# A change to a kernel

A Trainium2 kernel in raw Bass. Each change is traced through the code before it is run; then its result is given, and at the end why.

## The inputs

From the reference program:

~~~python
D_MODEL = 1024
BATCH = 1
SEQ = 256
DEPTH = 2
MEM_LEN = 256
BRANCH_W = D_MODEL
NH_M = 4
DV_M = BRANCH_W // NH_M
DQK_M = DV_M // 2
MLSTM_CHUNK = 64
CONV_K = 4
SGU_GROUPS = 4
SGU_CHUNK = 128
D_SGU = BRANCH_W
NH_X = 4
DH_X = BRANCH_W // NH_X
N_BRANCH = 3
DFF = 256 * ((8 * D_MODEL // 3 + 255) // 256)
N_NORMS = 7
EPS = 1e-6
NEG_INIT = -1e30
W_IN_SIZES = (2 * NH_M * DQK_M, NH_M * DV_M, NH_M * DV_M, NH_M, NH_M, D_SGU, D_SGU, NH_X * DH_X, N_BRANCH * BRANCH_W)
W_IN_COLS = sum(W_IN_SIZES)
GRID_W = 64
CTX_LEN = 256
NORM_EPS = 1e-6
FFN_DIM = 4 * D_MODEL
HEAD_DIM = 64
RWKV_DIM = D_MODEL // 2
RWKV_HEADS = RWKV_DIM // HEAD_DIM
DECAY_LORA = 64
AAA_LORA = 64
GATE_LORA = 128
RWKV_COLS = 3 * RWKV_DIM + DECAY_LORA + AAA_LORA + GATE_LORA
RWKV_GN_EPS = 64e-5
DIFF_V = 2 * HEAD_DIM
DIFF_HEADS = (D_MODEL // 2) // DIFF_V
DIFF_QK = DIFF_HEADS * 2 * HEAD_DIM
DIFF_COLS = 2 * DIFF_QK + DIFF_HEADS * DIFF_V
HYB_IN = RWKV_COLS + DIFF_COLS
Q_BLOCK = 128
def setup_inputs(seed=0):
    out = dict(first_inputs(seed))
    for name, value in second_inputs(seed + 1).items():
        if name != "x":
            out[name + "_2"] = value
    return out
def setup_inputs(seed=0):
    import zlib
    import numpy as np
    out = dict(_drawn_inputs(seed))
    spreads = {}
    factors = {'b_i': 8.0, 'norm_f_g_2': 3.006}
    for name, (base, spread) in spreads.items():
        noise = np.random.default_rng([zlib.crc32(name.encode()), seed]).standard_normal(out[name].shape)
        drawn = base * np.exp(spread * noise) if base else spread * noise
        out[name] = jnp.asarray(drawn.astype(out[name].dtype))
    for name, factor in factors.items():
        out[name] = (out[name] * factor).astype(out[name].dtype)
    return out
~~~

## The kernel

This version passes the check below. Parts that the changes do not touch are left out, as marked.

~~~python
import itertools
import math
from contextlib import ExitStack
import concourse.bass as bass
import numpy as np
from concourse import mybir
F32 = mybir.dt.float32
F32R = mybir.dt.float32r
ALU = mybir.AluOpType
ACT = mybir.ActivationFunctionType
AX = mybir.AxisListType.X
P = 128
D = 1024
KD = D // P
SEQ = 256
NT = SEQ // P
DEPTH = 2
EPS = 1e-6
BANK = 512
UNITS = 4
UNIT = KD * BANK // UNITS
# ... lines 22 to 28 stand in the diff
        self.steps_done = c.ctx.enter_context(c.nc.semaphore(name))
        self.turned = c.ctx.enter_context(c.nc.semaphore(name + "_turned"))
        self.hi_made = c.ctx.enter_context(c.nc.semaphore(name + "_hi_made"))
        self.steps = self.turns = 0
class Core:
    def __init__(self, nc, block, ctx):
        self.nc, self.block, self.ctx = nc, block, ctx
        self.steps_done = ctx.enter_context(nc.semaphore("steps_done"))
        self.steps = 0
        self.raw_arrived = [ctx.enter_context(nc.semaphore(f"raw_weights_arrived_{u}")) for u in range(UNITS)]
        self.hi_made = ctx.enter_context(nc.semaphore("weights_hi_made"))
        self.lo_made = ctx.enter_context(nc.semaphore("weights_lo_made"))
        self.pads_filled = ctx.enter_context(nc.semaphore("convolution_pads_filled"))
        self.taps_done = ctx.enter_context(nc.semaphore("convolution_taps_done"))
        self.input_transposed = ctx.enter_context(nc.semaphore("input_transposed"))
        self.input_hi_made = ctx.enter_context(nc.semaphore("input_hi_made"))
        self.multiplied = ctx.enter_context(nc.semaphore("units_multiplied"))
        self.taken_by_scalar = ctx.enter_context(nc.semaphore("products_taken_by_scalar"))
        self.taken_by_vector = ctx.enter_context(nc.semaphore("products_taken_by_vector"))
        self.params_arrived = ctx.enter_context(nc.semaphore("params_arrived"))
# ... lines 49 to 63 left out
        self.ps = ctx.enter_context(nc.psum_tensor("banks", [P, 8, BANK], F32))
# ... lines 65 to 67 left out
        self.diagonals_made = ctx.enter_context(nc.semaphore("gate_diagonals_made"))
        self.gates_multiplied = ctx.enter_context(nc.semaphore("gates_multiplied"))
        self.gates_spread = ctx.enter_context(nc.semaphore("gates_spread"))
        self.rows_multiplied = ctx.enter_context(nc.semaphore("rows_multiplied"))
# ... lines 72 to 74 left out
        self.mixed = ctx.enter_context(nc.semaphore("token_shifts_scaled"))
        self.mixings_done = 0
        self.pooled = [ctx.enter_context(nc.semaphore(f"scan_{n}_pooled")) for n in range(4)]
        self.tile = [Chain(self, f"tile_{t}_steps_done") for t in range(NT)]
        self.side = Chain(self, "side_steps_done")
        self.memory_arrived = ctx.enter_context(nc.semaphore("memory_arrived"))
        self.mixing_arrived = ctx.enter_context(nc.semaphore("mixing_weights_arrived"))
        self.mixing_ready = ctx.enter_context(nc.semaphore("mixing_weights_ready"))
# ... lines 83 to 92 stand in the diff
        self.units_split = self.half = 0
        self.ring, self.taps, self.roots = RING, 0, 0
        self.decays_spread = [ctx.enter_context(nc.semaphore(f"decays_{n}_spread")) for n in range(4)]
        self.root_tried = ctx.enter_context(nc.semaphore("root_tried"))
        self.skip_made = ctx.enter_context(nc.semaphore("skip_products_made"))
        self.steps_of_size = Chain(self, "step_sizes_steps_done")
    def sb(self, name, shape, dtype=F32):
        return self.ctx.enter_context(self.nc.sbuf_tensor(name, shape, dtype))
# ... lines 101 to 103 left out
        def _(pe):
            pe.wait_ge(self.steps_done, n)
        @self.block.vector
        def _(v):
            v.wait_ge(self.steps_done, n)
        @self.block.scalar
        def _(s):
            s.wait_ge(self.steps_done, n)
    def end_chains(self, chains=None):
        for chain in chains or self.chains:
            n = chain.steps
            @self.block.tensor
            def _(pe):
                pe.wait_ge(chain.steps_done, n)
            @self.block.vector
            def _(v):
                v.wait_ge(chain.steps_done, n)
            @self.block.scalar
            def _(s):
                s.wait_ge(chain.steps_done, n)
            @self.block.gpsimd
            def _(g):
                g.wait_ge(chain.steps_done, n)
    def load(self, dst, src):
        at = self.steps
        @self.block.gpsimd
        def _(pool):
            pool.wait_ge(self.steps_done, at)
            pool.dma_start(dst, src).then_inc(self.params_arrived, 16)
# ... lines 133 to 136 left out
        def _(pe):
            pe.wait_ge(self.params_arrived, n)
        @self.block.vector
        def _(v):
            v.wait_ge(self.params_arrived, n)
        @self.block.scalar
        def _(s):
            s.wait_ge(self.params_arrived, n)
        @self.block.gpsimd
        def _(g):
            g.wait_ge(self.params_arrived, n)
    def prime(self):
        @self.block.tensor
        def _(pe):
            pe.sem_inc(self.multiplied, 2)
        @self.block.scalar
        def _(s):
            s.sem_inc(self.taken_by_scalar, 2)
        @self.block.vector
        def _(v):
            v.sem_inc(self.taken_by_vector, 2)
            v.sem_inc(self.lo_made, UNITS)
    def split_input(self, x, hi, lo):
        at, made = self.steps, self.inputs_split
        pieces = [slice(k, k + KD // 4) for k in range(0, KD, KD // 4)]
# ... lines 162 to 179 left out
        def _(s):
            for u in range(2):
                self.hi_unit(s, u, c0, m0)
        @self.block.vector
        def _(v):
            for u in range(2):
                self.lo_unit(v, u, m0)
# ... lines 187 to 196 left out
        last = s.activation(self.w_hi[:, u % 2, :], self.raw[:, u, :], ACT.Copy)
# ... lines 198 to 202 left out
        last = v.tensor_tensor(self.w_lo[:, u % 2, :], self.raw[:, u, :], self.w_hi[:, u % 2, :].bitcast(F32),
                               ALU.subtract)
# ... lines 205 to 215 left out
        def _(sp):
            sp.wait_ge(self.lo_made, n + 1)
            sp.dma_start(raw, source).then_inc(self.raw_arrived[n % UNITS], 16)
# ... lines 219 to 244 left out
    def gemm(self, count, source, shape, product, take_scalar, take_vector, after_scalar=False,
             finish=None, more=False, hold=None, tiles_made=None):
        nc, at, g0 = self.nc, self.steps, self.taken
        ahead, left, h0 = self.units_ahead, self.left_to_empty, self.next_half
# ... lines 249 to 349 left out
        def _(pe):
            pe.wait_ge(self.taken_by_scalar, n)
            pe.wait_ge(self.taken_by_vector, n)
        @self.block.scalar
        def _(s):
            s.wait_ge(self.taken_by_scalar, n)
            s.wait_ge(self.taken_by_vector, n)
        @self.block.vector
        def _(v):
            v.wait_ge(self.taken_by_scalar, n)
            v.wait_ge(self.taken_by_vector, n)
        @self.block.gpsimd
        def _(g):
            g.wait_ge(self.taken_by_scalar, n)
            g.wait_ge(self.taken_by_vector, n)
    def gemm_token_major(self, tiles, count, source, width, take_scalar, take_vector, after_scalar=False,
                         more=False, hold=None, tiles_made=None):
# ... lines 367 to 380 left out
    def gemm_feature_major(self, tokens, count, source, take_scalar, take_vector, after_scalar=False,
                           finish=None, more=False, hold=None):
# ... lines 383 to 390 left out
    def gemm_rows(self, x, k_chunks, tiles, w_rows, staged):
        nc, at = self.nc, self.steps
# ... lines 393 to 398 left out
        def piece(k):
# ... lines 400 to 411 left out
        def _(pe):
            pe.wait_ge(self.steps_done, at)
            def multiply(chunk, first, last_chunk, halves):
                for u in range(UNITS):
# ... lines 416 to 420 left out
                    for n, t in order:
# ... lines 422 to 424 left out
                        for half in (range(2) if halves else (u % 2,)):
                            columns = slice(half * BANK, (half + 1) * BANK) if halves else slice(0, BANK)
# ... lines 427 to 478 left out
        ps = self.ps
# ... lines 480 to 493 left out
        ident, ps = self.ident, self.ps
# ... lines 495 to 531 left out
    def input_from(self, x, hi, lo, tiles):
        self.split_first_weights()
        at, t0, made, ident = self.steps, self.inputs_transposed, self.inputs_split, self.ident
        quads = [(t, k) for t in range(tiles) for k in range(0, KD, 4)]
        def place(buf, t, k):
# ... lines 537 to 565 left out
        def _(v):
            v.wait_ge(self.steps_done, self.steps)
            v.tensor_scalar(ss, ss, scale, eps, ALU.mult, ALU.add).then_inc(self.steps_done, 1)
        self.steps += 1
        @self.block.scalar
        def _(s):
            s.wait_ge(self.steps_done, self.steps)
            s.activation(ss, ss, ACT.Sqrt).then_inc(self.steps_done, 1)
        self.steps += 1
        @self.block.vector
        def _(v):
            v.wait_ge(self.steps_done, self.steps)
            v.reciprocal(ss, ss).then_inc(self.steps_done, 1)
# ... lines 579 to 598 left out
        def _(v):
            v.wait_ge(self.steps_done, self.steps)
            v.tensor_scalar(z, e, 2.0, None, ALU.add).then_inc(self.steps_done, 1)
        self.steps += 1
        @self.block.vector
        def _(v):
            v.wait_ge(self.steps_done, self.steps)
            v.reciprocal(z, z).then_inc(self.steps_done, 1)
        self.steps += 1
        @self.block.vector
        def _(v):
            v.wait_ge(self.steps_done, self.steps)
            v.tensor_tensor(z, z, e, ALU.mult).then_inc(self.steps_done, 1)
        self.steps += 1
        @self.block.vector
        def _(v):
            v.wait_ge(self.steps_done, self.steps)
            v.tensor_tensor(z2, z, z, ALU.mult).then_inc(self.steps_done, 1)
        self.steps += 1
        @self.block.vector
        def _(v):
            v.wait_ge(self.steps_done, self.steps)
            v.tensor_scalar(out, z2, 1.0 / 17, None, ALU.mult).then_inc(self.steps_done, 1)
# ... lines 622 to 629 left out
        def _(v):
            v.wait_ge(self.steps_done, self.steps)
            v.scalar_tensor_tensor(out, out, 1.0, z, ALU.add, ALU.mult).then_inc(self.steps_done, 1)
        self.steps += 1
        @self.block.vector
        def _(v):
            v.wait_ge(self.steps_done, self.steps)
            v.tensor_scalar(out, out, 2.0, None, ALU.mult).then_inc(self.steps_done, 1)
# ... lines 638 to 640 left out
        def _(s):
            s.wait_ge(self.steps_done, self.steps)
            s.activation(t1, x, ACT.Abs).then_inc(self.steps_done, 1)
        self.steps += 1
        @self.block.scalar
        def _(s):
            s.wait_ge(self.steps_done, self.steps)
            s.activation(t2, t1, ACT.Exp, scale=-1.0).then_inc(self.steps_done, 1)
# ... lines 649 to 651 left out
        def _(v):
            v.wait_ge(self.steps_done, self.steps)
            v.scalar_tensor_tensor(out, x, 0.0, out, ALU.max, ALU.add).then_inc(self.steps_done, 1)
# ... lines 655 to 663 left out
def column_chunks(w, first, width=BANK):
# ... lines 665 to 683 left out
    c.after = c.sb("mask_row_after_column", [P, NT, SEQ])
# ... lines 685 to 692 left out
    def _(s):
        s.wait_ge(c.steps_done, c.steps)
# ... lines 695 to 701 left out
    def _(pe):
        pe.wait_ge(c.steps_done, c.steps)
# ... lines 704 to 725 left out
        last = None
# ... lines 727 to 730 left out
        last = None
# ... lines 732 to 736 left out
    def __init__(self, c, place, banks, width=BANK):
        self.place = place
        self.scalar = [n for n in range(banks) if n % 2 == 0]
        self.vector = [n for n in range(banks) if n % 2 == 1]
        self.bank = lambda b: c.ps[:, b, 0:width]
# ... lines 742 to 749 left out
        self.pieces = pieces or [None] * len(units)
        self.multiplied = self.taken = None
        self.emitted, self.numbers, self.banks = False, {}, None
class Stream:
    def __init__(self, c, stretches):
        self.c = c
        self.todo = [(s, u) for s in stretches for u in range(len(s.units))]
# ... lines 757 to 764 left out
        first = c.units_split - self.split
# ... lines 766 to 797 left out
    def begin(self, stretch):
# ... lines 799 to 801 left out
        free = c.taken if stretch.whole else c.taken - 1
# ... lines 803 to 840 left out
class Slot:
    def __init__(self, c, n, buf):
        self.c, self.buf, self.fills = c, buf, 0
        self.arrived = c.ctx.enter_context(c.nc.semaphore(f"gain_{n}_arrived"))
# ... lines 845 to 853 left out
def token_units(w, first, width=BANK):
# ... lines 855 to 892 left out
def rows_stretch(c, hidden, k_chunks, w_rows):
# ... lines 894 to 899 left out
    def product(pe, banks, u, part, hi, lo):
        k, tokens, staged = ks[u], slice(part * P, (part + 1) * P), c.staged[:, stretch.numbers[u] % RING]
        for half in range(2) if u < full else (u % 2,):
            columns = slice(half * BANK, (half + 1) * BANK) if u < full else slice(0, BANK)
# ... lines 904 to 922 left out
    def _(s):
        s.wait_ge(ch.steps_done, ch.steps)
        s.activation(ss, ss, ACT.Sqrt, bias=c.eps[:, 0:1]).then_inc(ch.steps_done, 1)
# ... lines 926 to 928 left out
    def _(v):
        v.wait_ge(ch.steps_done, ch.steps)
        v.reciprocal(ss, ss).then_inc(ch.steps_done, 1)
# ... lines 932 to 951 left out
    first, second = c.tile
# ... lines 953 to 959 left out
    for t, ch in enumerate(c.tile):
# ... lines 961 to 968 left out
def normed_input(c, gain, x, stream, arrived=None):
    for t, ch in enumerate(c.tile):
# ... lines 971 to 979 left out
    for t, ch in enumerate(c.tile):
# ... lines 981 to 984 left out
            v.wait_ge(ch.steps_done, ch.steps)
            v.scalar_tensor_tensor(c.y[:, t, :], c.h[:, t, :], c.ss[:, t, 1:2], gain.buf, ALU.mult,
                                   ALU.mult).then_inc(ch.steps_done, 1)
# ... lines 988 to 994 stand in the diff
    def place(buf, q):
        return buf[:, 4 * q:4 * q + 4, t * P:(t + 1) * P]
    def bank(q):
        return c.ps[:, banks + q, :].rearrange("p (j t) -> p j t", t=P)
    for q in range(2):
        @c.block.tensor
        def _(pe):
            if q == 0:
                pe.wait_ge(ch.steps_done, ch.steps)
            for j in range(4):
                k = 4 * q + j
                src = y[q][:, j * P:(j + 1) * P] if isinstance(y, tuple) else y[:, k * P:(k + 1) * P]
                last = pe.transpose(bank(q)[:, j, :], src, c.ident[:, :])
            last.then_inc(ch.turned, 1)
        @c.block.scalar
        def _(s):
            s.wait_ge(ch.turned, ch.turns + q + 1)
            s.activation(place(hi, q), bank(q), ACT.Copy).then_inc(ch.hi_made, 1)
# ... lines 1013 to 1022 left out
    def _(v):
        v.wait_ge(ch.steps_done, ch.steps)
        v.tensor_scalar(z, e, 2.0, None, ALU.add).then_inc(ch.steps_done, 1)
    ch.steps += 1
    @ch.block.vector
    def _(v):
        v.wait_ge(ch.steps_done, ch.steps)
        v.reciprocal(z, z).then_inc(ch.steps_done, 1)
    ch.steps += 1
    @ch.block.vector
    def _(v):
        v.wait_ge(ch.steps_done, ch.steps)
        v.tensor_tensor(z, z, e, ALU.mult).then_inc(ch.steps_done, 1)
    ch.steps += 1
    @ch.block.vector
    def _(v):
        v.wait_ge(ch.steps_done, ch.steps)
        v.tensor_tensor(z2, z, z, ALU.mult).then_inc(ch.steps_done, 1)
# ... lines 1041 to 1043 left out
    def _(v):
        v.wait_ge(ch.steps_done, ch.steps)
        v.tensor_scalar(out, z2, 1.0 / 17, None, ALU.mult).then_inc(ch.steps_done, 1)
# ... lines 1047 to 1056 left out
    def _(v):
        v.wait_ge(ch.steps_done, ch.steps)
        v.scalar_tensor_tensor(out, out, 1.0, z, ALU.add, ALU.mult).then_inc(ch.steps_done, 1)
# ... lines 1060 to 1067 left out
    ch = c.side
# ... lines 1069 to 1085 left out
    def _(s):
        s.wait_ge(ch.steps_done, ch.steps)
        s.activation(t1, f, ACT.Abs).then_inc(ch.steps_done, 1)
    ch.steps += 1
    @ch.block.scalar
    def _(s):
        s.wait_ge(ch.steps_done, ch.steps)
        s.activation(t2, t1, ACT.Exp, scale=-1.0).then_inc(ch.steps_done, 1)
# ... lines 1094 to 1097 left out
    def _(v):
        v.wait_ge(ch.steps_done, ch.steps)
        v.tensor_scalar(t2, f, 0.0, None, ALU.min).then_inc(ch.steps_done, 1)
    ch.steps += 1
    @ch.block.vector
    def _(v):
        v.wait_ge(ch.steps_done, ch.steps)
        v.scalar_tensor_tensor(lf, lf, -2.0, t2, ALU.mult, ALU.add).then_inc(ch.steps_done, 1)
    ch.steps += 1
    yield
def convolved(c, qk_t, qk_pad, conv_w, conv_b):
    ch = c.side
    for tap in range(4):
        for first in (0, 4):
            @ch.block.vector
            def _(v):
                v.wait_ge(ch.steps_done, ch.steps)
                for k in range(first, first + 4):
                    src, weight = qk_pad[:, k, tap:tap + SEQ], conv_w[:, k, tap:tap + 1]
# ... lines 1117 to 1123 left out
    for first in (0, 2, 4, 6):
# ... lines 1125 to 1135 left out
    ch, ps, sm = c.side, c.ps, c.small
# ... lines 1137 to 1156 left out
    def bank(first, h, cut=SEQ):
        return ps[:, first + h // 2, h % 2 * SEQ:h % 2 * SEQ + cut]
    def four(first, cut=SEQ):
# ... lines 1160 to 1262 left out
        yield from group_norms(ch, [bank(6, h) for h in range(heads)], [y[:, h, :] for h in range(heads)], stats, mv,
                               rs, d2)
# ... lines 1265 to 1273 left out
    for first in range(0, n, 4):
# ... lines 1275 to 1299 left out
    def _(s):
        s.wait_ge(ch.steps_done, ch.steps)
        s.activation(rs, rs, ACT.Sqrt).then_inc(ch.steps_done, 1)
# ... lines 1303 to 1305 left out
    def _(v):
        v.wait_ge(ch.steps_done, ch.steps)
        v.reciprocal(rs, rs).then_inc(ch.steps_done, 1)
    ch.steps += 1
    for first in range(0, n, 4):
# ... lines 1311 to 1318 left out
def spatial_gating(c, u, v_tok, w_t, bias, gain, shift, stretch):
    groups, dg = 4, 256
    ch, ps, sm = c.side, c.ps, c.small
# ... lines 1322 to 1328 left out
    pieces = [v_tok[:, t, g * dg:(g + 1) * dg] for t in range(NT) for g in range(groups)]
# ... lines 1330 to 1366 left out
def memory_attention(c, q_t, k_t, v_tok, out, p, p_t, stretch):
    heads, dh = 4, 256
    scale = float(dh) ** -0.5
    ch, ps = c.side, c.ps
# ... lines 1371 to 1375 left out
    for t in range(NT):
# ... lines 1377 to 1424 left out
        def _(s):
            s.wait_ge(ch.steps_done, ch.steps)
            s.activation(p_t[:, 0:2, :], four(6)[:, 0:2, :], ACT.Copy).then_inc(ch.steps_done, 1)
# ... lines 1428 to 1452 left out
HIDDEN, ACTED = 0, 5632
QK_PAD, V_TOK, O_TOK, U_TOK, SV_TOK, XQ_T, GATES = 0, 2072, 4120, 6168, 8216, 10264, 12312
MORE_AT, LD_AT, X_AT, K_T, V_MEM = 16408, 20504, 22040, 26136, 28184
MOD_AT = ACTED + 2 * BANK
QK_T, R_AT, DI_AT, GAINS_AT, THIRD = 30232, 32280, 34328, 35352, 38424
CONTEXT, INPUT, PARAMS, WORK_AT = 18560, 20608, 24704, 28800
ARENA = 40576
def first_block(c, a):
    h, z = c.h, c.arena
    x_in, more_in = (tuple(cols(buf, n * KD * SEQ, KD, SEQ) for n in range(2)) for buf in c.inputs_at)
# ... lines 1463 to 1465 left out
    slots = [Slot(c, n, cols(z, GAINS_AT + n * D, D)) for n in range(3)]
# ... lines 1467 to 1471 left out
    v_tok, o_tok, u_tok, sv_tok = (cols(z, at, NT, D) for at in (V_TOK, O_TOK, U_TOK, SV_TOK))
    w_t, y_x = cols(z, V_TOK, 4, P), sv_tok
    xq_t, gates = cols(z, XQ_T, KD, SEQ), cols(z, GATES, 4, NT, BANK)
# ... lines 1475 to 1478 left out
    lds = [cols(z, LD_AT, 4, P), cols(z, LD_AT + 512, 4, SEQ)]
    dm, s_t = cols(z, R_AT, 4, SEQ), cols(z, R_AT + D, 4, SEQ)
    p, p_t = dm, s_t
# ... lines 1482 to 1558 stand in the diff
        def _(g):
            for semaphore, value in ends:
                g.wait_ge(semaphore, value)
        c.load(cols(z, CONTEXT, NT, D), a["ctx_2"].rearrange("o (t p) d -> p (o t) d", p=P))
    def condition():
        ch = c.side
        @ch.block.scalar
        def _(s):
            s.wait_ge(c.conditions_arrived, 32)
            s.wait_ge(ch.steps_done, ch.steps)
            s.activation(cols(c.conditions, 0, KD, 2).rearrange("p k s -> p s k"), cond,
                         ACT.Silu).then_inc(ch.steps_done, 1)
        @ch.block.vector
        def _(v):
            v.wait_ge(ch.steps_done, ch.steps)
            v.memset(c.conditions[:, 2 * KD:], 0.0).then_inc(ch.steps_done, 1)
        ch.steps += 2
        return chain_end(ch)
    def params_needed():
# ... lines 1578 to 1581 left out
        def _(pe):
            pe.wait_ge(*conditions_made)
        yield
    def scales():
        ch = c.side
        for layer in range(DEPTH):
# ... lines 1588 to 1615 left out
    def run(stream, side=None, following=None):
        stream.following = following
        for _ in stream.run():
# ... lines 1619 to 1628 left out
    def memory_input(layer):
        ch = c.side
        if layer:
            bring_memory(*[chain_end(chain) for chain in c.tile + [ch]])
        for _ in range(8):
# ... lines 1634 to 1661 left out
        for t in range(NT):
            @ch.block.vector
            def _(v):
                slots[0].wait(v)
# ... lines 1666 to 1674 left out
    def branches(layer, st):
        ch = c.side
# ... lines 1677 to 1694 left out
        def _(g):
            slots[0].wait(g)
# ... lines 1697 to 1703 left out
        end = chain_end(ch)
        @c.block.gpsimd
        def _(g):
            g.wait_ge(*end)
# ... lines 1708 to 1712 left out
            g.affine_select(out=w_t, in_=w_t, compare_op=ALU.is_ge, fill=0.0, base=0, pattern=[[0, 4], [1, P]],
                            channel_multiplier=-1).then_inc(c.mixing_ready, 1)
        yield from emitted(st["u"])
        yield
# ... lines 1717 to 1722 stand in the diff
            @ch.block.scalar
            def _(s):
                s.wait_ge(c.multiplied, st["kv"].multiplied)
            feature_major(c, ch, y_m[:, t, :], more_in, t, 4 + 2 * t)
            yield
        st["y_m"] = chain_end(ch)
        yield from memory_attention(c, xq_t, k_t, v_mem, y_x, p, p_t, st["kv"])
        yield from emitted(st["merge 0"])
        yield
        for t in range(NT):
            @ch.block.scalar
            def _(s):
                s.wait_ge(c.multiplied, st["merge 0"].multiplied)
# ... lines 1736 to 1741 stand in the diff
            @ch.block.scalar
            def _(s):
                s.wait_ge(c.multiplied, st["gates"].multiplied)
# ... lines 1745 to 1750 stand in the diff
        def rows_by(dst, func):
            def scalar(s, banks):
                return s.activation(dst, c.ps[:, banks:banks + 2, :], func)
            return scalar
        def features_by(dst):
            def scalar(s, banks):
                return s.activation(dst, bank_features(c, banks), ACT.Copy)
            return scalar
        def eight_times(pe, banks, u, part, hi, lo):
            k = 2 * u + part
            return c.three_products(pe, c.ps[0:8, banks, 0:SEQ], hi[:, part, :], lo[:, part, :], x_in[0][:, k, :],
                                    x_in[1][:, k, :], k == 0, k == KD - 1)
# ... lines 1763 to 1783 left out
        out[-2].ready = lambda: c.block.tensor(lambda pe: pe.wait_ge(*st["memory"]))
# ... lines 1785 to 1787 left out
        def gate(which, i):
            at = (2 * which + i) % 4
            def scalar(s, banks):
                if which == 2:
                    s.wait_ge(c.taken_by_vector, st[f"merge 0 {i}"].taken)
                return s.activation(gates[:, at, :, :], c.ps[:, banks:banks + 2, :], ACT.Sigmoid)
            return Stretch(token_units(w_in, 6 * D + 8 + which * D + i * BANK), token, scalar)
        def merge(which, i):
# ... lines 1796 to 1804 left out
            def ready():
# ... lines 1806 to 1809 left out
                def _(pe):
                    pe.wait_ge(*st[name])
# ... lines 1812 to 1814 left out
        for which in range(3):
# ... lines 1816 to 1827 left out
    for layer in range(DEPTH):
        par = 200 + 52 * layer
        c.load(cols(c.small, par, 4), a["b_i"][layer, :].partition_broadcast(P))
        c.load(cols(c.small, par + 4, 4), a["b_f"][layer, :].partition_broadcast(P))
        c.load(cols(c.small, par + 8, KD, 4), a["conv_w"][layer])
        c.load(cols(c.small, par + 40, KD), a["conv_b"][layer])
        c.load(cols(c.small, par + 48, 4), a["sgu_b_s"][layer])
    c.load(pick, a["pick"])
    c.load(ada_b, a["ada_b_2"])
    c.load(norm1_g, a["norm1_g_2"])
    c.load(norm2_g, a["norm2_g_2"])
    bring_memory()
    stream = feed_forward_streams(0, 0)
    try_root(c)
# ... lines 1842 to 1865 stand in the diff
        run(stream, side, outs)
        for _ in side:
            pass
        for t in range(NT):
            ch = c.tile[t]
            @ch.block.tensor
            def _(pe):
                taken(pe, c, st["merge 2"])
# ... lines 1874 to 1879 stand in the diff
        normed_input(c, slots[1], x_in, stream)
        if layer + 1 < DEPTH:
            slots[1].fill(g[layer + 1, 1, :], *[chain_end(ch) for ch in c.tile])
# ... lines 1883 to 1894 stand in the diff
            slots[2].fill(g[layer + 1, 2, :], *[chain_end(ch) for ch in c.tile])
            normed_input(c, slots[0], x_in, stream)
HEADS, HD = 8, 64
RW = HEADS * HD
HYB = 3328
Q_AT = 1792
# ... lines 1901 to 1953 left out
        for semaphore, value in ends:
# ... lines 1955 to 1961 left out
    def _(s):
        s.wait_ge(c.steps_done, n)
    @c.block.vector
    def _(v):
        v.wait_ge(c.steps_done, n)
    @c.block.tensor
    def _(pe):
        pe.wait_ge(c.steps_done, n)
def modulated_input(c, layer, which, tiles, y, hi, lo, stream=None):
    chains, ps = c.rows_chains[:tiles], c.ps
# ... lines 1972 to 2038 left out
    first = min(tiles, 3)
# ... lines 2040 to 2054 left out
class Gate:
# ... lines 2056 to 2066 left out
    def spread(self, banks, free):
# ... lines 2068 to 2078 left out
        multiplied = c.gates_spread_count
# ... lines 2080 to 2090 left out
    def _(v):
        v.wait_ge(*gate.made)
    for t, ch in enumerate(c.rows_chains[:tiles]):
# ... lines 2094 to 2115 left out
        self.rows = cols(c.z, 0, ROWS, HYB)
# ... lines 2117 to 2151 left out
def mixed_tokens(c, m, ch, attended):
    ps, rows, quarter = c.ps, m.rows, Q_AT // 4
# ... lines 2154 to 2197 left out
    def _(v):
        v.wait_ge(ch.steps_done, ch.steps)
        v.tensor_tensor(m.kk, k, m.k_k.unsqueeze(1).broadcast_to([P, ROWS, RW]), ALU.mult).then_inc(ch.steps_done, 1)
# ... lines 2201 to 2208 left out
    def _(s):
        s.wait_ge(ch.steps_done, ch.steps)
        s.activation(square, m.kk, ACT.Square).then_inc(ch.steps_done, 1)
# ... lines 2212 to 2214 left out
        for bank, src in ((0, low), (1, gd)):
# ... lines 2216 to 2226 left out
    def _(s):
        s.wait_ge(ch.steps_done, ch.steps)
        s.activation(m.low_t.rearrange("p a t -> p (a t)"), ps[:, 0, :], ACT.Copy).then_inc(ch.steps_done, 1)
# ... lines 2230 to 2232 left out
    def _(v):
        v.wait_ge(ch.steps_done, ch.steps)
        v.tensor_scalar(ss, ss, 1.0, 1e-12, ALU.mult, ALU.add).then_inc(ch.steps_done, 1)
# ... lines 2236 to 2244 left out
    def _(s):
        s.wait_ge(ch.steps_done, ch.steps)
        s.activation(ss, ss, ACT.Sqrt).then_inc(ch.steps_done, 1)
# ... lines 2248 to 2250 left out
    def _(v):
        v.wait_ge(ch.steps_done, ch.steps)
        v.reciprocal(ss, ss).then_inc(ch.steps_done, 1)
# ... lines 2254 to 2264 left out
        for semaphore, value in attended:
# ... lines 2266 to 2270 left out
def differential_attention(c, m, n, ch, attended):
    scale = HD ** -0.5
    ps, small, x_t = c.ps, c.small, cols_of(c.x_t)
# ... lines 2274 to 2280 left out
    at = 128 + 8 * n
# ... lines 2282 to 2339 left out
    for src, first, dst in plain:
# ... lines 2341 to 2374 left out
    def _(pe):
        for semaphore, value in attended:
            pe.wait_ge(semaphore, value)
# ... lines 2378 to 2490 left out
    def _(v):
        v.wait_ge(ch.steps_done, ch.steps)
        v.tensor_scalar(ss, ss, 1.0 / P, EPS, ALU.mult, ALU.add).then_inc(ch.steps_done, 1)
# ... lines 2494 to 2496 left out
    def _(s):
        s.wait_ge(ch.steps_done, ch.steps)
        s.activation(ss, ss, ACT.Sqrt).then_inc(ch.steps_done, 1)
# ... lines 2500 to 2502 left out
    def _(v):
        v.wait_ge(ch.steps_done, ch.steps)
        v.reciprocal(ss, ss).then_inc(ch.steps_done, 1)
# ... lines 2506 to 2508 left out
    def _(v):
        v.wait_ge(ch.steps_done, ch.steps)
        v.tensor_scalar(ss, ss, 1.0 - LAM_INIT, None, ALU.mult).then_inc(ch.steps_done, 1)
# ... lines 2512 to 2541 left out
        for semaphore, value in ready:
# ... lines 2543 to 2555 left out
    def _(v):
        v.wait_ge(ch.steps_done, ch.steps)
        v.tensor_tensor(y_h, y_h, over_width(mean), ALU.subtract).then_inc(ch.steps_done, 1)
# ... lines 2559 to 2561 left out
    def _(s):
        s.wait_ge(ch.steps_done, ch.steps)
        s.activation(square, y, ACT.Square).then_inc(ch.steps_done, 1)
# ... lines 2565 to 2567 left out
    def _(v):
        v.wait_ge(ch.steps_done, ch.steps)
        v.reduce_sum(ss, heads_of(square), AX).then_inc(ch.steps_done, 1)
# ... lines 2571 to 2573 left out
    def _(v):
        v.wait_ge(ch.steps_done, ch.steps)
        v.tensor_scalar(ss, ss, 1.0 / HD, 64e-5, ALU.mult, ALU.add).then_inc(ch.steps_done, 1)
# ... lines 2577 to 2579 left out
    def _(s):
        s.wait_ge(ch.steps_done, ch.steps)
        s.activation(ss, ss, ACT.Sqrt).then_inc(ch.steps_done, 1)
    @ch.block.vector
    def _(v):
        v.wait_ge(ch.steps_done, ch.steps)
        v.tensor_tensor(heads_of(square), heads_of(v_tok), over_width(mine), ALU.mult).then_inc(ch.steps_done, 1)
# ... lines 2587 to 2596 left out
    def _(v):
        v.wait_ge(ch.steps_done, ch.steps)
        v.tensor_tensor(y_h, y_h, over_width(ss), ALU.mult).then_inc(ch.steps_done, 1)
# ... lines 2600 to 2602 left out
    def _(v):
        v.wait_ge(ch.steps_done, ch.steps)
        v.tensor_tensor(y, y, gain, ALU.mult).then_inc(ch.steps_done, 1)
# ... lines 2606 to 2608 left out
    def _(v):
        v.wait_ge(ch.steps_done, ch.steps)
        v.tensor_tensor(y, y, square, ALU.add).then_inc(ch.steps_done, 1)
# ... lines 2612 to 2614 left out
    def _(v):
        v.wait_ge(ch.steps_done, ch.steps)
        v.tensor_tensor(y, y, g, ALU.mult).then_inc(ch.steps_done, 1)
    ch.steps += 1
    yield
def hybrid_mixer(c, a, out):
    m = Mixing(c, a)
    rows, ps, small, w = m.rows, c.ps, c.small, c.work
# ... lines 2623 to 2637 left out
    pieces = [cols(w, 7168 + 512 * n, 512) for n in range(9)] + [m.k_k]
# ... lines 2639 to 2675 left out
        def bank(self, n, first=0, width=BANK, parts=P):
# ... lines 2677 to 2699 left out
        d, ch = g.d, g.chain
# ... lines 2701 to 2779 left out
        def _(p):
            p.tensor_tensor(g.part, g.kmod, r_k[:, g.columns], ALU.mult).then_inc(g.pooled, 1)
# ... lines 2782 to 3051 left out
    def scan(g, begun):
        after, ahead = (slice(HD, P), slice(0, HD)) if g.d == 0 else (slice(0, HD), slice(HD, P))
# ... lines 3054 to 3086 left out
    after, ticks, late = None, 0, False
# ... lines 3088 to 3103 left out
    def _(pe):
        for semaphore, value in scan_ends:
            pe.wait_ge(semaphore, value)
    @c.block.vector
    def _(v):
        for semaphore, value in scan_ends:
            v.wait_ge(semaphore, value)
    @c.block.scalar
    def _(s):
        for semaphore, value in scan_ends:
            s.wait_ge(semaphore, value)
    @c.block.gpsimd
    def _(p):
        for semaphore, value in scan_ends:
            p.wait_ge(semaphore, value)
# ... lines 3119 to 3121 left out
    def _(p):
        for semaphore, value in all_ends:
            p.wait_ge(semaphore, value)
    c.load(c.hc, a["ctx_2"].rearrange("o (t p) d -> p (o t) d", p=P))
    @c.block.sync
    def _(sp):
        for semaphore, value in all_ends:
            sp.wait_ge(semaphore, value)
# ... lines 3130 to 3138 left out
    def _(v):
        v.wait_ge(c.params_arrived, context_arrived)
        v.wait_ge(*gate.made)
    def add_gated(i, half, v):
        columns = bass.ds(i * BANK, BANK)
# ... lines 3144 to 3185 left out
class StateSpaceInput:
# ... lines 3187 to 3198 left out
        at = {"xs": 0, "b": D_IN // P, "c": D_IN // P + SSD_G}
# ... lines 3200 to 3224 left out
        c.units_split = c.chunks * UNITS
        self.stream = Stream(c, [self.sizes] + self.inputs + self.keys + [z[0], self.queries[0], z[1], self.queries[1], z[2], z[3]])
# ... lines 3227 to 3229 left out
        def _(pe):
            pe.wait_ge(c.steps_done, n)
# ... lines 3232 to 3257 left out
        c, ch = self.c, self.c.side
# ... lines 3259 to 3266 left out
    def rows(self):
        c, ch = self.c, self.c.side
# ... lines 3269 to 3291 left out
        for i, (stretch, src, dst) in enumerate(pairs):
# ... lines 3293 to 3327 left out
        c, ch = self.c, self.c.side
# ... lines 3329 to 3337 left out
        c, ch, raw, (t1, t2, t3) = self.c, self.c.steps_of_size, self.raw, self.temps
# ... lines 3339 to 3392 left out
    def run(self):
        c = self.c
        beside = [self.step_sizes(), self.rows()]
        for _ in itertools.chain(self.stream.run(), itertools.repeat(None)):
            beside = [side for side in beside if next(side, True) is None]
# ... lines 3398 to 3401 left out
        skip, last = 1, c.taken
# ... lines 3403 to 3408 left out
def ssd_mixer(c, a, out, parts, inputs):
    ps, small, w = c.ps, c.small, c.work
# ... lines 3411 to 3413 left out
    free = cols_of(c.x_t)
    before = cols_of(c.future)[:, 2 * P:3 * P]
# ... lines 3416 to 3442 left out
        ch, main = g.chain, tile < NT
# ... lines 3444 to 3615 left out
        at = 0
# ... lines 3617 to 3626 left out
    def _(p):
        p.wait_ge(c.steps_done, begun)
# ... lines 3629 to 3632 left out
    def _(p):
        for semaphore, value in ends:
            p.wait_ge(semaphore, value)
# ... lines 3636 to 3642 left out
    def _(v):
        for semaphore, value in ends:
            v.wait_ge(semaphore, value)
    for t, ch in enumerate(c.tile):
# ... lines 3647 to 3661 left out
    for t, ch in enumerate(c.tile):
# ... lines 3663 to 3703 left out
    def _(pe):
        for semaphore, value in ends:
            pe.wait_ge(semaphore, value)
    @c.block.vector
    def _(v):
        for semaphore, value in ends:
            v.wait_ge(semaphore, value)
    @c.block.scalar
    def _(s):
        for semaphore, value in ends:
            s.wait_ge(semaphore, value)
    @c.block.gpsimd
    def _(g):
        for semaphore, value in ends:
            g.wait_ge(semaphore, value)
# ... lines 3719 to 3725 left out
def second_block(c, a):
    y4 = cols(c.work, 0, ROWS, D)
    parted(c, c.rows_chains)
    for layer in range(DEPTH):
# ... lines 3730 to 3743 left out
        def _(p):
            p.wait_ge(c.steps_done, n)
# ... lines 3746 to 3753 left out
        def relu(i, half, s):
            src = c.ps[:, half * 4:half * 4 + banks, :].rearrange("p b n -> p (b n)")
# ... lines 3756 to 3772 left out
    ctx = ExitStack()
    with ctx:
        block = ctx.enter_context(nc.Block())
        c = Core(nc, block, ctx)
        c.h = c.sb("residual", [P, NT, D])
        c.small = c.sb("small", [P, 512])
        arena_at = nc.sbuf_base
        c.arena = c.sb("arena", [P, ARENA])
# ... lines 3781 to 3790 left out
        c.mods = c.sb("modulations", [P, DEPTH, 6 * KD, 2])
        c.conditions = c.sb("conditions", [P, 2 * KD + STRIP - 2])
# ... lines 3793 to 3806 left out
        last = c.steps
# ... lines 3808 to 3832 left out
~~~

## The check

Each version is built for the chip and then run in the instruction-level simulator with its race detector on. The run must end, and the outputs must be finite and agree with the reference within bounds. A version can fail by a data race, a semaphore race, a deadlock, NaN or inf, wrong values, a read of memory that it has not written, or a refusal by the build. The simulator fills memory that was never written with NaN and refuses most reads of bytes that still belong to an earlier tile.

## Change 1, to the kernel above

~~~diff
--- before.py
+++ after.py
@@ -22,7 +22,8 @@
 RING = 3
 STAGGER = 25
 STRIP = 32
-MOD_SLOTS = 5
+MOD_SLOTS = 9
+MOD_ARRIVALS = 12
 class Chain:
     def __init__(self, c, name):
         self.block, self.nc = c.block, c.nc
@@ -83,10 +84,10 @@
         self.gate_scaled = ctx.enter_context(nc.semaphore("output_gate_scaled"))
         self.gated = ctx.enter_context(nc.semaphore("branch_gated"))
         self.memories = self.mixings = self.gates_scaled = self.gatings = 0
-        self.mods_arrived = [ctx.enter_context(nc.semaphore(f"modulation_weights_arrived_{n}")) for n in range(MOD_SLOTS)]
+        self.mods_arrived = [ctx.enter_context(nc.semaphore(f"modulation_weights_arrived_{n}")) for n in range(MOD_ARRIVALS)]
         self.mods_multiplied = ctx.enter_context(nc.semaphore("modulations_multiplied"))
-        self.mods_taken = ctx.enter_context(nc.semaphore("modulations_taken"))
-        self.mod_rows_taken = 0
+        self.mods_brought = self.mod_pieces = self.mod_groups = 0
+        self.mods_at = {}
         self.rows_gained = ctx.enter_context(nc.semaphore("rows_times_gain_made"))
         self.gained = 0
         self.rows_chains = self.tile + [Chain(self, f"tile_{t}_steps_done") for t in range(NT, ROWS)]
@@ -988,7 +989,7 @@
         ch.steps += 1
     stream.split_ahead(2)
     for t, ch in enumerate(c.tile):
-        feature_major(c, ch, c.y[:, t, :], x, t, 4 + 2 * t)
+        feature_major(c, ch, c.y[:, t, :], x, t, 2 * t)
     stream.split_ahead(3)
 def feature_major(c, ch, y, x, t, banks):
     hi, lo = x
@@ -1482,77 +1483,104 @@
     i_f = cols(c.small, 0, NT, 8)
     if_rows = cols(z, GATES, SEQ)[0:8]
     lf, t1, t2, t3 = (cols(c.small, 16 + 8 * n, NT, 4) for n in range(4))
-    mod_rows, pick = cols(z, GATES, 2, SEQ), cols(c.small, 448, 2, 2)
-    mod_slots = [cols(z, MOD_AT + n * UNIT, 2, BANK) for n in range(MOD_SLOTS)]
+    mod_rows, pick = cols(z, LD_AT, 3, SEQ), cols(c.small, 448, 2, 2)
     ada_b, cond = cols(c.small, 304, DEPTH, 48), cols(c.small, 432, 2, KD)
     norm1_g, norm2_g = cols(c.small, 400, DEPTH, KD), cols(c.small, 416, DEPTH, KD)
     def chain_end(ch):
         return ch.steps_done, ch.steps
-    def bring_modulation_weights(m, free=()):
+    def bring_modulation_weights(at, *free):
+        m = c.mods_brought
         u, n = m % UNITS, m // UNITS
         src = token_units(a["ada_w_2"][n // 12], n % 12 * BANK)[u][0]
+        used = [piece for piece, place in c.mods_at.items() if place == at]
         @c.block.gpsimd
         def _(g):
             for semaphore, value in free:
                 g.wait_ge(semaphore, value)
-            if m >= MOD_SLOTS:
-                g.wait_ge(c.mods_multiplied, m - MOD_SLOTS + 1)
-            g.dma_start(mod_slots[m % MOD_SLOTS], src).then_inc(c.mods_arrived[m % MOD_SLOTS], 16)
-    def modulation_columns(first, free):
-        ch = c.side
-        m, end = first * UNITS, (first + 6) * UNITS
-        for ahead in range(MOD_SLOTS):
-            bring_modulation_weights(m + ahead, free if ahead == 0 else ())
-        for n in range(first, first + 6):
-            layer, at = n // 12, n % 12 * 4
-            rows_free = c.mod_rows_taken
+            if used or m >= MOD_ARRIVALS:
+                g.wait_ge(c.mods_multiplied, max(used + [m - MOD_ARRIVALS]) + 1)
+            g.dma_start(cols(z, at, 2, BANK), src).then_inc(c.mods_arrived[m % MOD_ARRIVALS], 16)
+        c.mods_at[m] = at
+        c.mods_brought += 1
+    def multiply_modulation():
+        ch, m = c.side, c.mod_pieces
+        u, area = m % UNITS, m // UNITS - c.mod_groups
+        slot = cols(z, c.mods_at[m], 2, BANK)
+        bank, columns = 6 + area // 2, slice(area % 2 * SEQ, (area % 2 + 1) * SEQ)
+        @c.block.tensor
+        def _(pe):
+            pe.wait_ge(c.mods_arrived[m % MOD_ARRIVALS], 16 * (m // MOD_ARRIVALS + 1))
+            if u == 0:
+                pe.wait_ge(ch.steps_done, ch.steps)
+            for j in range(2):
+                k = 2 * u + j
+                for half in range(2):
+                    strip = (2 * j + half) * STRIP
+                    last = pe.matmul(c.ps[strip:strip + STRIP, bank, columns], c.conditions[:, 2 * k:2 * k + STRIP],
+                                     slot[:, j, half * SEQ:(half + 1) * SEQ], start=(u == 0), stop=(u == UNITS - 1))
+            last.then_inc(c.mods_multiplied, 1)
+        c.mod_pieces += 1
+    def modulation_sums():
+        ch, first, pieces = c.side, c.mod_groups, c.mod_pieces
+        count = pieces // UNITS - first
+        c.mod_groups += count
+        if not count:
+            return
+        @c.block.scalar
+        def _(s):
+            s.wait_ge(c.mods_multiplied, pieces)
+            s.wait_ge(ch.steps_done, ch.steps)
+            for i in range(count):
+                last = s.activation(mod_rows[:, i, :], c.ps[:, 6 + i // 2, i % 2 * SEQ:(i % 2 + 1) * SEQ], ACT.Copy)
+            last.then_inc(ch.steps_done, 1)
+        ch.steps += 1
+        yield
+        yield
+        @c.block.tensor
+        def _(pe):
+            pe.wait_ge(ch.steps_done, ch.steps)
+            for i in range(count):
+                for j in range(4):
+                    at = SEQ + 8 * i + 2 * j
+                    last = pe.matmul(c.ps[:, 7, at:at + 2], mod_rows[:, i, j % 2 * P:(j % 2 + 1) * P],
+                                     pick[:, j // 2, :], start=True, stop=True)
+            last.then_inc(ch.steps_done, 1)
+        ch.steps += 1
+        yield
+        @c.block.vector
+        def _(v):
+            v.wait_ge(ch.steps_done, ch.steps)
+            for i in range(count):
+                layer, at = (first + i) // 12, (first + i) % 12 * 4
+                columns = c.ps[:, 7, SEQ + 8 * i:SEQ + 8 * i + 8].rearrange("p (j s) -> p j s", s=2)
+                last = v.tensor_tensor(c.mods[:, layer, at:at + 4, :], columns,
+                                       ada_b[:, layer, at:at + 4].unsqueeze(2).broadcast_to([P, 4, 2]), ALU.add)
+            last.then_inc(ch.steps_done, 1)
+        ch.steps += 1
+        yield
+    def modulation_groups(beside, ahead):
+        free = [chain_end(ch) for ch in c.tile + [c.side]]
+        first, end = c.mods_brought, c.mods_brought + UNITS * beside + ahead
+        def bring_some():
+            while c.mods_brought < min(end, c.mod_pieces + MOD_SLOTS):
+                at = MOD_AT + (c.mods_brought - first) % MOD_SLOTS * UNIT
+                bring_modulation_weights(at, (c.multiplied, c.units_split - 1), *(free if at == MOD_AT else ()))
+                yield
+                yield
+        for _ in range(beside):
             for u in range(UNITS):
+                yield from bring_some()
+                multiply_modulation()
                 yield
-                slot = mod_slots[m % MOD_SLOTS]
-                @c.block.tensor
-                def _(pe):
-                    pe.wait_ge(c.mods_arrived[m % MOD_SLOTS], 16 * (m // MOD_SLOTS + 1))
-                    if u == 0:
-                        pe.wait_ge(c.mods_taken, rows_free)
-                    for j in range(2):
-                        k = 2 * u + j
-                        for half in range(2):
-                            strip = (2 * j + half) * STRIP
-                            last = pe.matmul(c.ps[strip:strip + STRIP, 6, 0:SEQ], c.conditions[:, 2 * k:2 * k + STRIP],
-                                             slot[:, j, half * SEQ:(half + 1) * SEQ], start=(u == 0),
-                                             stop=(u == UNITS - 1))
-                    last.then_inc(c.mods_multiplied, 1)
-                m += 1
-                if m - 1 + MOD_SLOTS < end:
-                    bring_modulation_weights(m - 1 + MOD_SLOTS)
-            yield
-            summed = m
-            @c.block.scalar
-            def _(s):
-                s.wait_ge(c.mods_multiplied, summed)
-                s.wait_ge(ch.steps_done, ch.steps)
-                s.activation(mod_rows[:, n % 2, :], c.ps[:, 6, 0:SEQ], ACT.Copy).then_inc(c.mods_taken, 1)
-            c.mod_rows_taken += 1
-            yield
-            taken_now = c.mod_rows_taken
-            @ch.block.tensor
-            def _(pe):
-                pe.wait_ge(c.mods_taken, taken_now)
-                pe.wait_ge(ch.steps_done, ch.steps)
-                for j in range(4):
-                    last = pe.matmul(c.ps[:, 7, 2 * j:2 * j + 2], mod_rows[:, n % 2, j % 2 * P:(j % 2 + 1) * P],
-                                     pick[:, j // 2, :], start=True, stop=True)
-                last.then_inc(ch.steps_done, 1)
-            ch.steps += 1
-            yield
-            @ch.block.vector
-            def _(v):
-                v.wait_ge(ch.steps_done, ch.steps)
-                v.tensor_tensor(c.mods[:, layer, at:at + 4, :], c.ps[:, 7, 0:8].rearrange("p (j s) -> p j s", s=2),
-                                ada_b[:, layer, at:at + 4].unsqueeze(2).broadcast_to([P, 4, 2]),
-                                ALU.add).then_inc(ch.steps_done, 1)
-            ch.steps += 1
-            yield
+            yield from modulation_sums()
+        yield from bring_some()
+    def more_modulations(stream, count):
+        rows = stream.todo[-1][0]
+        for i in range(count):
+            bring_modulation_weights(i * UNIT, (c.lo_made, rows.numbers[4 * i + 3] + 1 + UNITS))
+    def multiply_modulations():
+        while c.mod_pieces < c.mods_brought:
+            multiply_modulation()
     def bring_context():
         ends = [chain_end(ch) for ch in c.tile + [c.side]]
         @c.block.gpsimd
@@ -1717,6 +1745,8 @@
         yield from spatial_gating(c, u_tok, sv_tok, w_t, bias, slots[1], slots[2], st["u"])
         slots[1].fill(a["norm_g"][layer, 4, :], chain_end(ch))
         slots[2].fill(a["norm_g"][layer, 5, :], chain_end(ch))
+        for i in range(4):
+            bring_modulation_weights(V_TOK + i * UNIT, chain_end(ch))
         yield from emitted(st["kv"])
         yield
         for t in range(NT):
@@ -1736,6 +1766,8 @@
             feature_major(c, ch, u_tok[:, t, :], more_in, t, 4 + 2 * t)
             yield
         st["y_s"] = chain_end(ch)
+        for i in range(2):
+            bring_modulation_weights(U_TOK + i * UNIT, chain_end(ch))
         yield from emitted(st["gates"])
         yield
         for t in range(NT):
@@ -1745,6 +1777,8 @@
             feature_major(c, ch, y_x[:, t, :], x_in, t, 4 + 2 * t)
             yield
         st["y_x"] = chain_end(ch)
+        for i in range(2):
+            bring_modulation_weights(SV_TOK + i * UNIT, chain_end(ch))
     def mixing_stretches(layer, st, side):
         w_in, w_mkv, w_branch = a["w_in"][layer], a["w_mkv"][layer], a["w_branch"][layer]
         token, feature = tokens_times(c, x_in), features_times(c, x_in)
@@ -1842,24 +1876,28 @@
     normed_input(c, slots[0], x_in, stream, c.x_arrived)
     for layer in range(DEPTH):
         slots[0].fill(g[layer, 6, :], *[chain_end(ch) for ch in c.tile])
-        memory = itertools.chain(memory_input(layer), params_needed() if layer == 0 else (),
-                                 modulation_columns(12 * layer, [chain_end(ch) for ch in c.tile + [c.side]]))
+        memory = itertools.chain(modulation_sums(), memory_input(layer), params_needed() if layer == 0 else (),
+                                 modulation_groups(3 - layer, MOD_SLOTS + 3))
         st, sides = {}, []
         mixing = Stream(c, mixing_stretches(layer, st, sides))
         done = run(stream, memory, mixing)
         for _ in memory:
             pass
         st["memory"] = chain_end(c.side)
+        more_modulations(stream, 3)
+        multiply_modulations()
         stream = mixing
         add_normed(c, done, slots[1], 0.5)
         slots[1].fill(a["sgu_ln_g"][layer, :], *[chain_end(ch) for ch in c.tile])
+        normed_input(c, slots[2], x_in, stream)
         @c.block.vector
         def _(v):
+            v.wait_ge(c.mods_multiplied, c.mod_pieces)
+            v.wait_ge(c.side.steps_done, c.side.steps)
             v.memset(qk_pad[:, :, 0:3], 0.0).then_inc(c.side.steps_done, 1)
         c.side.steps += 1
-        normed_input(c, slots[2], x_in, stream)
         slots[2].fill(a["sgu_ln_b"][layer, :], *[chain_end(ch) for ch in c.tile])
-        side = branches(layer, st)
+        side = itertools.chain(modulation_sums(), branches(layer, st))
         sides.append(side)
         outs = Stream(c, [Stretch(token_units(a["w_out"][layer], i * BANK), halves_times(c, x_in, i), whole=True,
                                   ready=input_made if i == 0 else None) for i in range(2)])
@@ -1874,6 +1912,7 @@
             feature_major(c, ch, merged[:, t, :], x_in, t, 4 + 2 * t)
         stream = feed_forward_streams(layer, 1)
         done = run(outs, None, stream)
+        multiply_modulations()
         add_normed(c, done, slots[0], 1.0)
         if layer + 1 < DEPTH:
             slots[0].fill(g[layer + 1, 0, :], *[chain_end(ch) for ch in c.tile])
@@ -1883,12 +1922,16 @@
         if layer == DEPTH - 1:
             bring_context()
         following = feed_forward_streams(layer + 1, 0) if layer + 1 < DEPTH else None
-        columns = modulation_columns(12 * layer + 6, [chain_end(ch) for ch in c.tile + [c.side]])
+        last = layer == DEPTH - 1
+        columns = itertools.chain(modulation_sums(), modulation_groups(3, 0 if last else MOD_SLOTS + 3))
         done = run(stream, columns, following)
         for _ in columns:
             pass
-        if layer == DEPTH - 1:
+        if last:
             scales()
+        else:
+            more_modulations(stream, 3)
+            multiply_modulations()
         stream = following
         add_normed(c, done, slots[2], 0.5)
         if layer + 1 < DEPTH:
~~~

### Trace

1. Hunks in order.
   - Constants: MOD_SLOTS 5 to 9, new MOD_ARRIVALS 12.
   - Core: `mods_arrived` gets 12 semaphores, `mods_taken` goes, and `mods_brought`, `mod_pieces`, `mod_groups`, `mods_at` come.
   - `normed_input`: its transposes move from banks 4..7 to `2 * t`, banks 0..3.
   - `first_block`: `mod_rows` moves from `GATES` (2x256) to `LD_AT` (3x256). The weights are brought piecewise; sums use banks 6 and 7, and small results use bank 7 from column 256.
   - `branches`: weights are brought into V_TOK, U_TOK and SV_TOK.
   - Layer loop: the memory chain, the `qk_pad` memset after `normed_input`, `multiply_modulations`, `more_modulations`, and the last columns.

2. Piece counts. Does every group of four end with a sum?
   - Layer 0 memory: `modulation_groups(3, 12)` has end 24, but `min(end, c.mod_pieces + MOD_SLOTS)` gives 12 + 9 = 21 brought and 12 multiplied. `more_modulations(stream, 3)` makes 24, and `multiply_modulations` takes pieces to 24.
   - Branches: the sums take groups 3..5 (groups = 6). The 4 + 2 + 2 brings make 32, all multiplied after `outs`.
   - Columns: the sums take 2 groups (8). Three more groups make pieces 44, with 53 brought; three more make 56.
   - Layer 1: the sums take 3 groups (14). `modulation_groups(2, 12)` multiplies to 64 with 73 brought; three more make 76 = 19 groups. The branches make 84 = 21 groups, and the last columns make 96 = 24 groups, which is 2 x 12.
   The count closes exactly.

3. Bank areas. `area = m // UNITS - c.mod_groups` runs 0, 1, 2: bank 6 columns 0:256, bank 6 columns 256:512, bank 7 columns 0:256. Piece `u == 0` has `start=True`, and the next area in bank 6 begins only after the former group's fourth piece, so the first group's sum is complete. The Trainium skill's PSUM page says that such a start clears bits over the bank and not data, so the finished sum stays. The small products write bank 7 columns 256..279 after the scalar copies, because `pe.wait_ge(ch.steps_done, ch.steps)` follows their increment. The next sum's first piece also waits for the side chain. No open group is cut.

4. Arrivals. Piece m uses semaphore m % 12 and waits for 16 x (m // 12 + 1). For m = 12 the bring waits `mods_multiplied` >= at least 0 + 1, so piece 0's 16 has been seen by PE before the second DMA adds to the same semaphore. Slot reuse waits for `max(used ...) + 1`: piece 9 at 6656 waits for piece 0. Distinct slots run 6656 + 9 x 1024 = 15872, below MORE_AT = 16408. This closes.

5. `qk_pad` memset. `more_modulations` puts three pieces at 0..3071, over QK_PAD 0..2071. The memset now waits `v.wait_ge(c.mods_multiplied, c.mod_pieces)`, with 24 at layer 0, so the PE reads are finished. The bring's own guard, `rows.numbers[4 * i + 3] + 1 + UNITS` on `lo_made`, covers hidden chunks through a staging step whose lines are left out. It closes as far as printed.

6. Branch brings. V_TOK + 4 x 1024 = 4120..8215, U_TOK + 2 x 1024 = 6168..8215, SV_TOK 8216..10263. V_TOK pieces 2 and 3 end at 8216, so they cover 6168..8215, which is `u_tok`? V_TOK is `cols(z, 4120, NT, D)` and NT x D = 2048, so four pieces span `v_tok` (4120..6167) only if O_TOK, which begins at 4120, is the next array.

7. Correction of step 6: the constants line up as QK_PAD 0, V_TOK 2072, O_TOK 4120, U_TOK 6168, SV_TOK 8216. Four pieces from 2072 cover 2072..6167, that is `v_tok` and `o_tok`, and end where `u_tok` begins. `w_t` lies in `v_tok` and is finished at the end of `spatial_gating`; the wait is `chain_end(ch)` there. U_TOK and SV_TOK are brought after `feature_major` of the branch held in them, under the same kind of wait. Where `y_m` lies is left out.

8. Banks 0..3 in `normed_input`. The transposes wait for `ch.steps`, after the tile's residual update. Products in flight from other tiles are handled in left-out lines of `add_normed`. Nothing printed shows an overlap.

9. `mod_rows`: who else owns `LD_AT`? `cols(z, LD_AT, 3, SEQ)` covers 20504..21271. In the memory phase `more_in` is 16408..20503, so it ends just below. In branches `lds` uses 20504..22039, after the sums in the same side generator. Those uses close. Is there one more at the end? `CONTEXT` = 18560, and `c.load(cols(z, CONTEXT, NT, D), ...)` covers 2 x 1024 floats, 18560..20607. The two share 20504..20607: 104 floats, 416 bytes per partition. The old place, GATES = 12312..12823, lay outside it.

10. Timing of that overlap. In layer 1, `if layer == DEPTH - 1: bring_context()` stands before `columns = itertools.chain(modulation_sums(), modulation_groups(3, ...))`.
    - `bring_context` computes `ends` from the tile and side chains at that point, the Pool queue waits for them, and the DMA starts with `then_inc(self.params_arrived, 16)`.
    - Then `modulation_sums` with count 2 makes ScalarE write `mod_rows[:, 0, :]`, 20504..20759, waiting only for `mods_multiplied` >= 84 and the side chain at a value the DMA's wait also uses.
    - Neither wait includes `params_arrived`.
    Could an order come through a later modulation DMA on the same Pool queue? The first write needs only pieces up to 84, already brought. For later pieces, the Trainium skill's DMA page says two DMAs through one engine are not ordered without the completion semaphore. The DMA write and the ACT write, and the PE reads of `mod_rows`, touch the same bytes with nothing between them. After the first sum, three more groups write there again.

11. Weighing. Counts, areas, arrival semaphores and pad waits close. The context load against `mod_rows` is unordered on every schedule of the last layer, so a race report is the first forecast. Had the race not been reported, the tail of the second context tile could hold sums instead of context, giving wrong values. The left-out guards of step 5 and step 8 add lesser doubt.

Verdict before the run: it fails with a data race (chance of passing: 6 in 100).

### Result

The version failed with a data race.

~~~text
RaceCondition: Single-core race (core 0)
WRITE(arena) without proper synchronization with prior op WRITE(arena) which is Activation instruction #817, but this WRITE is only synchronized with Activation instructions through #815. The current op is SDMA packets on SWDGE queue 0 (qPoolDynamic) engines 0,1,2,3,4,5,6,7,8,9,10,11,12,13,14,15 (#122 on engine 0).
Prior Instruction I-21501 : ACT Activation wait:S[side_steps_done]>=294 out=[dt.float32@arena_set+20504:[[40576, 128], [1, 256]]] in=[dt.float32@banks_set+3072:[[4096, 128], [1, 256]], 0, 1, 0] func=ActivationFunctionType.Copy 
Current Instruction I-21473 :  PL DMACopy wait:S[steps_done]>=4 out=[dt.float32@arena_set+18560:[[40576, 128], [1024, 2], [1, 1024]]] in=[dt.float32@in_ctx_2_set:[[1024, 128], [131072, 2], [1, 1024]]] queue=qPoolDynamic mode=Copy oob_is_err=True cce_op=AluOpType.bypass single_packet=False ant_dge_precooked=False  update:S[params_arrived]+=16
~~~

## Trying a fix

Step 10 found this. The prior write, Activation #817 at `arena_set+20504`, is the copy into `mod_rows`; the current write, I-21473 from 18560 with rows of 1024, two per partition, is `bring_context`. Moving `mod_rows` above 20607 separates them and keeps the early load.

~~~diff
--- before.py
+++ after.py
@@ -1484,5 +1484,5 @@
     if_rows = cols(z, GATES, SEQ)[0:8]
     lf, t1, t2, t3 = (cols(c.small, 16 + 8 * n, NT, 4) for n in range(4))
-    mod_rows, pick = cols(z, LD_AT, 3, SEQ), cols(c.small, 448, 2, 2)
+    mod_rows, pick = cols(z, LD_AT + 128, 3, SEQ), cols(c.small, 448, 2, 2)
     ada_b, cond = cols(c.small, 304, DEPTH, 48), cols(c.small, 432, 2, KD)
     norm1_g, norm2_g = cols(c.small, 400, DEPTH, KD), cols(c.small, 416, DEPTH, KD)
~~~

The three rows now take 20632 to 21399, above the context's last float, 20607, and below `X_AT` at 22040, so the two writes share no bytes. They stay inside the `lds` range, which the side generator uses only after its sums. The 128 added floats could meet a use in left-out lines, and the second block's input area begins at 20608. Its ordering after the side chain is likely but unprinted; a pass is expected. Chance of passing: 84 in 100.

The patched version passed the check.

The pass confirms that moving the rows to 20632 removes the last race the check saw; the patched version was not run on a chip. It cures the fault: no byte is shared, and no wait is added. It keeps the early context load and all of the change. That `lds` is used only after the sums, and the order against the second block's input, rested on left-out lines.

## Why change 1 failed

The deciding rule, from the message and the code, is that two accesses to shared bytes, at least one of them a write, need something that orders them, whichever is issued first. Before the change, `mod_rows` lay at `GATES`, outside the context load; disjoint bytes protected it, not a wait. A chip could be harmed too: the Trainium skill's DMA page makes the completion semaphore the author's ordering, and ScalarE's copy waits on none for this load.

The trace in hindsight. Steps 9 and 10 decided it, and both hold. Step 6 is false: "V_TOK + 4 x 1024 = 4120..8215" and "`cols(z, 4120, NT, D)`"; `V_TOK` is 2072, so four pieces cover 2072..6167, as step 7 corrects.

Steps 5, 7 and 8 lean on left-out lines, for the staging guard, the place of `y_m` and `add_normed`; step 9's `more_in` range leans on the left-out `inputs_at`. The patched version keeps all of these and passes, which settles them for the simulator only.

To carry over. When a scratch buffer moves inside a shared arena, add up its first and last word against every other range of that arena, including a load issued early for the next block, and look for what orders each overlapping pair in which at least one access writes.
